# A change to a kernel

A Trainium2 kernel in Tile. Each change is traced through the code before it is run; then its result is given, and at the end why.

## The inputs

From the reference program:

~~~python
D_MODEL = 1024
BATCH = 1
SEQ = 512
DEPTH = 2
N_MIXERS = 2
EXPAND = 2
D_INNER = EXPAND * D_MODEL
CONV_WIDTH = 31
CONV_IN_PROJ = 3 * D_INNER
RET_HEADS = 4
RET_QK_DIM = D_MODEL // RET_HEADS
RET_V_DIM = D_INNER // RET_HEADS
RET_IN_PROJ = 2 * RET_HEADS * RET_QK_DIM + 2 * D_INNER
CHUNK = 128
ROPE_BASE = 10000.0
EPS = 1e-6
N_CONV_LAYERS = (DEPTH + 1) // 2
N_RET_LAYERS = DEPTH // 2
_first_inputs = first_inputs
_narrow_inputs = first_inputs
CTX_LEN = 256
GRID_W = 64
HEAD_DIM = 64
N_HEADS = 8
N_KV_HEADS = 2
GQA = N_HEADS // N_KV_HEADS
ATTN_WIDTH = N_HEADS * HEAD_DIM
KV_WIDTH = N_KV_HEADS * HEAD_DIM
WINDOW = 128
ATTN_BLOCK = 128
ATTN_SCALE = HEAD_DIM ** -0.5
CONV_WIDTH_2 = D_MODEL // 4
GM_WIDTH = D_MODEL // 4
GM_GROUPS = 4
GM_HEAD = GM_WIDTH // GM_GROUPS
MIX_WIDTH = ATTN_WIDTH + CONV_WIDTH_2 + GM_WIDTH
IN_WIDTH = ATTN_WIDTH + 2 * KV_WIDTH + 3 * CONV_WIDTH_2 + 2 * GM_WIDTH
N_GROUPS = 4
EXP_PER_GROUP = 8
TOP_K = 2
D_EXPERT = D_MODEL // 2
def setup_inputs(seed=0):
    out = dict(first_inputs(seed))
    for name, value in second_inputs(seed + 1).items():
        if name != "x":
            out[name + "_2"] = value
    return out
def setup_inputs(seed=0):
    import zlib
    import numpy as np
    out = dict(_drawn_inputs(seed))
    spreads = {}
    factors = {'attn_sink_2': 8.0, 'gm_bs_2': 8.0, 'b_rg_2': 5.139, 'b_re_2': 5.978}
    for name, (base, spread) in spreads.items():
        noise = np.random.default_rng([zlib.crc32(name.encode()), seed]).standard_normal(out[name].shape)
        drawn = base * np.exp(spread * noise) if base else spread * noise
        out[name] = __import__('jax').numpy.asarray(drawn.astype(out[name].dtype))
    for name, factor in factors.items():
        out[name] = (out[name] * factor).astype(out[name].dtype)
    return out
~~~

## The kernel

This version passes the check below. Parts that the changes do not touch are left out, as marked.

~~~python
import math
from collections import deque
from contextlib import ExitStack, contextmanager
import numpy as np
import concourse.bass as bass
import concourse.tile as tile
from concourse import mybir
from concourse._compat import with_exitstack
F32 = mybir.dt.float32
F32R = mybir.dt.float32r
BF16 = mybir.dt.bfloat16
I32 = mybir.dt.int32
# ... lines 13 to 17 left out
P = 128
D = 1024
S = 512
NT = S // P
KD = D // P
DI = 2048
KI = DI // P
TAPS = 31
RH = 4
EPS = 1e-6
HD = 64
NG, EPG = 4, 8
NE = NG * EPG
DEPTH = 3
# ... lines 32 to 38 stand in the diff
def const_arrays():
    c = {}
    c["ident"] = np.eye(P, dtype=np.float32)
    f = np.float32(10000.0) ** (-np.arange(P, dtype=np.float32) / np.float32(P))
    c["invf"] = f.astype(np.float32)[:, None]
    sel = np.zeros((P, 1), np.float32)
    sel[::32] = 1.0 / DI
    c["selmean"] = sel
    sel = np.zeros((P, 32), np.float32)
    sel[0::32, 0] = 1.0
    sel[1::32, 1] = 1.0
    c["selmod"] = sel
    p = np.arange(P, dtype=np.float64)[:, None]
    n = np.arange(S, dtype=np.float64)[None, :]
    dec = []
    for h in range(RH):
        g = 1.0 - 2.0 ** (-5.0 - h)
        dec.append(np.where(n >= p, g ** np.maximum(n - p, 0.0), 0.0) / 16.0)
    c["dec"] = np.concatenate(dec, 1).astype(np.float32)
    dd = np.arange(P) % HD
    fr = (np.float32(10000.0) ** (-np.arange(16, dtype=np.float32) / np.float32(16))).astype(np.float32)
    t = np.arange(S)
    pos = np.where((dd < 32)[:, None], (t // 64)[None, :], (t % 64)[None, :]).astype(np.float32)
    ang = (pos * fr[dd % 16][:, None]).astype(np.float32).astype(np.float64)
    c["rcos"] = np.cos(ang).astype(np.float32)
    c["rsin"] = np.sin(ang).astype(np.float32)
    rot = np.zeros((P, P), np.float32)
# ... lines 66 to 70 left out
    c["rot"] = rot
    i = np.arange(P)
    c["maskl"] = np.where(i[None, :] >= i[:, None], 0.0, -1e30).astype(np.float32)
    c["maskr"] = np.where(i[None, :] <= i[:, None], 0.0, -1e30).astype(np.float32)
    c["tri"] = (i[:, None] < i[None, :]).astype(np.float32)
    c["slot"] = np.tile((i % BS).astype(np.float32), (P, 1))
    c["slots"] = np.tile(i.astype(np.float32), (P, 1))
    e = np.arange(NE)[:, None]
    c["tab"] = np.tile((16 * e + np.arange(2)).reshape(-1).astype(np.float32), (P, 1))
# ... lines 80 to 86 stand in the diff
def const_layout():
    off, lay = 0, {}
    for k, a in const_arrays().items():
        lay[k] = (off, a.shape[1])
        off += a.shape[1]
    return lay, off
def const_pack():
    return np.ascontiguousarray(np.concatenate(list(const_arrays().values()), 1))
class Made:
# ... lines 96 to 101 left out
class Net:
    GAIN, NP = 0.7, 13
    def __init__(self, ctx, tc, aps):
# ... lines 105 to 107 left out
        self.cp = ctx.enter_context(tc.tile_pool(name="cp", bufs=1))
        self.ps = ctx.enter_context(tc.tile_pool(name="ps", bufs=8, space=PSUM))
        self.dp = ctx.enter_context(tc.tile_pool(name="dp", bufs=1, space=DRAM))
        self.ring = ctx.enter_context(tc.tile_pool(name="ring", bufs=4))
        lay, w = const_layout()
        self.clay = lay
        self.small = ctx.enter_context(tc.tile_pool(name="small", bufs=1))
        self.x = self.cp.tile([P, NT, D], F32, name="x")
        for t in range(NT):
            nc.sync.dma_start(self.x[:, t], aps["x"][0, t * P:(t + 1) * P])
        self.ident = self.const("ident", self.cp)
# ... lines 119 to 126 stand in the diff
        self.pre = {}
    def nm(self, s):
        self.n += 1
        return f"{s}_{self.n}"
    def const(self, key, pool, queue=None):
        o, w = self.clay[key]
        t = pool.tile([P, w], F32, name=f"c_{key}")
        (queue or self.nc.scalar).dma_start(t, self.a["consts"][:, o:o + w])
        return t
    def bank(self):
        return self.ps.tile([P, 512], F32, tag="ps", name=self.nm("ps"))
# ... lines 138 to 149 left out
    def rsqrt(self, v, n, eng=None):
        nc = self.nc
        eng = eng or nc.vector
        i = self.tmp.tile([P, n], I32, tag=f"rsi{n}", name=self.nm("rs"))
        h = self.tmp.tile([P, n], F32, tag=f"rsh{n}", name=self.nm("rs"))
        a = self.tmp.tile([P, n], F32, tag=f"rsa{n}", name=self.nm("rs"))
        nc.vector.tensor_scalar(i, v.bitcast(I32), 1, None, op0=ALU.logical_shift_right)
        nc.vector.tensor_scalar(i, i, -1.0, float(0x5F3759DF), op0=ALU.mult, op1=ALU.add)
# ... lines 158 to 168 left out
    def columns(self, vecs, pool, name):
# ... lines 170 to 178 left out
        nc.tensor.transpose(ps[:, :rows], r[:rows], self.ident[:rows, :rows])
# ... lines 180 to 182 left out
    def phase(self, name, pages):
# ... lines 184 to 187 left out
        st.callback(lambda old: self.__dict__.update(old), {k: self.__dict__.get(k) for k in ("tmp", "bc")})
        self.tmp = ent(self.tc.tile_pool(name="tmp_" + name, bufs=2))
        self.bc = ent(self.tc.tile_pool(name="bc_" + name, bufs=1))
# ... lines 191 to 193 left out
    def pieces(self, pool=None, first=None):
        left = [first] if first is not None else []
        def get(*shape):
# ... lines 197 to 201 left out
            return t.rearrange(f"p ({' '.join(names)}) -> p {' '.join(names)}", **dict(zip(names, shape)))
        return get
    def split(self, raw, dst=None):
        h, l = dst or (self.page("wh", F32R), self.page("wl", F32R))
        self.nc.scalar.copy(h, raw)
        self.nc.vector.tensor_tensor(l, raw, h.bitcast(F32), op=ALU.subtract)
        return h, l
    def rms_start(self, pool=None, slot=None):
        self.xn, self.xslot = {}, slot
# ... lines 211 to 215 left out
    def rms_T(self, gcol):
# ... lines 217 to 219 left out
        nc.vector.tensor_scalar(v, v, 1.0 / D, EPS, op0=ALU.mult, op1=ALU.add)
# ... lines 221 to 225 left out
        def make(k):
            ps = self.bank()
            c = (k % 4) * P
            for t in range(NT):
                nc.tensor.transpose(ps[:, t * P:(t + 1) * P], xn[t, k // 4][:, c:c + P], self.ident)
            h, l = self.page("hT", F32R), self.page("hT", F32R)
            nc.scalar.activation(h, ps, AF.Copy, scale=gcol[:, k:k + 1])
            nc.vector.scalar_tensor_tensor(l, ps, gcol[:, k:k + 1], h.bitcast(F32), op0=ALU.mult, op1=ALU.subtract)
            return h, l
        return Made(make)
    def mm3(self, out, sh, sl, mh, ml, first, last):
        mm = self.nc.tensor.matmul
        mm(out, lhsT=sh, rhs=mh, start=first, stop=False)
        mm(out, lhsT=sh, rhs=ml, start=False, stop=False)
        mm(out, lhsT=sl, rhs=mh, start=False, stop=last)
    def split_cols(self, w, k, js):
        nc, n = self.nc, len(js) * P
        raw = w[:, k].rearrange("p (q c) -> p q c", c=P)[:, js[0]:js[-1] + 1:js[1] - js[0]]
        if n <= 256:
            pg = self.page("w2", F32R)
# ... lines 246 to 250 left out
        nc.vector.tensor_tensor(view(l), raw, view(h).bitcast(F32), op=ALU.subtract)
# ... lines 252 to 257 left out
    def proj_cols(self, w, hT, done, groups=((0, 1), (2, 3)), then=None):
        cost = 0.06 + 0.54 * len(groups[0]) / 4
        for i, js in enumerate(groups):
            banks = [self.bank() for _ in js]
            for k in range(KD):
                hi, lo = hT(k)
                wh, wl = self.cols_parts(w, k, js)
                self.pre.pop((id(w), js, k))
                for n, b in enumerate(banks):
                    c = slice(n * P, (n + 1) * P)
                    self.mm3(b, wh[:, c], wl[:, c], hi, lo, k == 0, k == KD - 1)
# ... lines 269 to 274 left out
            for j, b in zip(js, banks):
                done(j, b)
    def proj_rows(self, parts, hT, banks, nk=KD, then=None):
        for k in range(nk):
            wh, wl = parts(k)
            hi, lo = hT(k)
            for t, b in enumerate(banks):
                s = slice(t * P, (t + 1) * P)
# ... lines 283 to 289 left out
    def load_w(self, src, pool=None):
        w = self.wslot(pool)
        self.nc.sync.dma_start(w, src.rearrange("(k p) f -> p k f", p=P))
        return w
    def out_proj(self, w, yT, after, between, late):
        nc = self.nc
        def parts(half):
            ws = [self.load_w(w[r * D:(r + 1) * D, half * 512:(half + 1) * 512]) for r in range(2)]
            def raw(k):
                if (half, k) == (1, 6):
# ... lines 300 to 305 left out
        for half in range(2):
            banks = [self.bank() for _ in range(NT)]
            self.proj_rows(pt[half], yT, banks, KI, None if half else pt[1])
            for t in range(NT):
                xs = self.x[:, t, half * 512:(half + 1) * 512]
                nc.vector.tensor_tensor(xs, xs, banks[t], op=ALU.add)
                after(t, half)
    def conv(self):
        nc, a = self.nc, self.a
        bc = self.bc
# ... lines 316 to 318 left out
        cols = self.columns([a["conv_norm"][0], a["conv_dw_b"][0], a["conv_ln_g"][0], a["conv_ln_b"][0],
                             a["ret_norm"][0]], self.cp, "cols")
# ... lines 321 to 326 left out
        dwT = bc.tile([P, KI, TAPS], F32, name="dwT")
        for q, dw in enumerate(dws):
            ps = self.bank()
            for i in range(4):
                nc.tensor.transpose(ps[:, i * 32:i * 32 + TAPS], dw[:TAPS, i * P:(i + 1) * P],
                                    self.ident[:TAPS, :TAPS])
            nc.vector.tensor_copy(dwT[:, q * 4:q * 4 + 4],
                                  ps[:, :128].rearrange("p (m k) -> p m k", k=32)[:, :, :TAPS])
        ones32 = bc.tile([P, 32], F32, name="ones32")
# ... lines 336 to 341 left out
        def statistics():
            for b, i in zip(sums, range(2)):
                for m, *r in squares:
                    g = m % 4
                    nc.tensor.matmul(b[32 * g:32 * g + 32], lhsT=ones32, rhs=r[i], start=m < 4, stop=m >= KI - 4,
                                     skip_group_check=True, tile_position=(0, 32 * g))
            squares.clear()
        def dwconv(m, u):
# ... lines 350 to 364 left out
            def last():
                c, sq = cs[m], self.page("sq")
# ... lines 367 to 373 left out
            aside = [(0.0, (lambda t=t: side(t))) for t in range(npool)]
# ... lines 375 to 396 left out
        def chunk(j):
# ... lines 398 to 400 left out
            for q, o in enumerate((1, 0)):
                src = w_in[:, o * DI + j * 256:o * DI + (j + 1) * 256]
# ... lines 403 to 424 left out
        part = [self.page("part") for _ in range(2)]
# ... lines 426 to 439 left out
        for q, src in enumerate((r, st[:, 0])):
# ... lines 441 to 509 left out
    def retention(self, cos, sin):
# ... lines 511 to 580 left out
                ss = self.tmp.tile([P, 1], F32, tag="vs", name=self.nm("vs"), bufs=4)
# ... lines 582 to 590 left out
        def finish(h, yT, then):
            for n in range(2):
                banks = [self.bank() for _ in range(NT)]
                self.proj_rows(wo(h)[n], yT, banks, 4, then if n else wo(h)[1])
                for t in range(NT):
                    xs = self.x[:, t, n * 512:(n + 1) * 512]
# ... lines 597 to 666 left out
    def scale_rows(self):
        g, b = self.vec(self.a["ln2_g_2"][0], self.spare[:2]), self.vec(self.a["ln2_b_2"][0], self.spare[2:])
        for h in range(2):
            for v in (g[h], b[h]):
                self.nc.gpsimd.tensor_scalar(v, v, ALPHA, None, op0=ALU.mult)
            for t in range(NT):
                xs = self.x[:, t, h * 512:(h + 1) * 512]
                self.nc.gpsimd.tensor_tensor(xs, xs, g[h], op=ALU.mult)
                self.nc.gpsimd.tensor_tensor(xs, xs, b[h], op=ALU.add)
    def vec(self, src, dst=None, queue=None):
# ... lines 677 to 736 left out
    def ada_load(self, n):
        for _ in range(min(n, len(self.ada_todo))):
            l, c = self.ada_todo.popleft()
            if c % 4 == 0:
# ... lines 741 to 743 left out
                src = self.a["b_ada_2"][l, c * 512:(c + 4) * 512].rearrange("(g f) -> g f", g=4)
# ... lines 745 to 752 left out
    def ada_chunk(self, l, c, w):
        nc, a = self.nc, self.a
        b = self.bank()
        for i in range(2):
            for g in range(4):
                k = 2 * g + i
                nc.tensor.matmul(b[32 * g:32 * g + 32], lhsT=self.cact[:, k], rhs=w[:, k], start=i == 0, stop=i == 1,
                                 skip_group_check=True, tile_position=(0, 32 * g))
        part = self.page("ada") if self.ada_slot is None else self.ada_slot[:, c % 4]
        nc.scalar.copy(part, b)
        self.ada_parts.append(part)
        if len(self.ada_parts) == 4:
# ... lines 765 to 768 left out
            for g in range(4):
                nc.tensor.matmul(b[32 * g:32 * g + 32], lhsT=self.selmod, rhs=self.ada_parts[g], start=True, stop=True,
                                 skip_group_check=True, tile_position=(0, 32 * g))
# ... lines 772 to 775 left out
    def bcast(self, src, pool=None, name="bcast", add=None):
# ... lines 777 to 801 left out
    def attn_consts(self, l):
        nc, bc, ld = self.nc, self.bc, self.ald
# ... lines 804 to 856 left out
    def attention(self, l, rows):
# ... lines 858 to 861 left out
        mm = nc.tensor.matmul
        lo64, hi64 = slice(0, HD), slice(HD, P)
        half = (lo64, hi64)
        nt = NT if last else NT + NC_
# ... lines 866 to 925 left out
        def gm_mix():
            for tp in range(nt // 2):
                b = self.bank()
                gv, gu = (d[tp].rearrange("p (t g d) -> p g t d", t=2, g=4) for d in (gvp, gup))
                bv = b.rearrange("p (g t d) -> p g t d", g=4, t=2)
# ... lines 931 to 1058 left out
        def cdone2(j, b):
            if j < 2:
                nc.scalar.copy(cc["c"][:, j * 256:(j + 1) * 256], b)
            else:
                c = slice((j - 2) * 256, (j - 1) * 256)
# ... lines 1064 to 1068 left out
        turned = []
        def done0(r, b):
            turned.append((r, rope(b)))
            if r % 2:
# ... lines 1073 to 1075 left out
                while turned:
                    r, t = turned.pop(0)
# ... lines 1078 to 1084 left out
        if not last:
            for n in range(NC_):
                units += [(qc, n, 0, 0, mixc, rp) for rp in range(2)]
            for rp in range(2):
                for i, m in enumerate(halves(L[:, 5 + rp])):
# ... lines 1090 to 1095 left out
        def scores(u, i):
            qs, n, lo, hi, _, rp = units[u]
            d, r, nl = st[u], 2 * rp + i, (hi - lo) * P
            tok = slice(n * P, (n + 1) * P)
            mx = small("mx", 2, 2)
            bl = {}
            for g in range(2 if nl else 0):
                b = bl[g] = self.bank()
                ks = slice(lo * P, hi * P)
                mm(b[:, :nl], lhsT=qs[r][g][:, tok], rhs=kk[g][:, ks], start=True, stop=False)
                marks = ([(0, "maskl")] if lo < n else []) + ([(nl - P, "maskr")] if hi > n + 1 else [])
                mm(b[:, :nl], lhsT=qs[r][g][:, tok], rhs=kl[g][:, ks], start=False, stop=not marks)
                for j, (o, m) in enumerate(marks):
                    mm(b[:, o:o + P], lhsT=self.identb, rhs=self.mask[m], start=False, stop=j == len(marks) - 1)
            b = self.bank()
            for g in range(2):
                c = slice(g * 256, (g + 1) * 256)
                mm(b[:, c], lhsT=qs[r][g][:, tok], rhs=kkc[g], start=True, stop=False)
                mm(b[:, c], lhsT=qs[r][g][:, tok], rhs=klc[g], start=False, stop=True)
# ... lines 1115 to 1120 left out
            def exponentials():
                pc = d["pc"][i] = pg("pc")
                for g in range(2):
                    bias = d["nm"][:, i, g:g + 1]
                    c = slice(g * 256, (g + 1) * 256)
# ... lines 1126 to 1140 left out
        def turn(u, j):
            d, nb = st[u], units[u][3] - units[u][2]
            b, t = self.bank(), pg("pT")
            for g in range(2):
                for i in range(2):
                    src = d["pl"][i, g][:, j * P:(j + 1) * P] if j < nb else \
                        d["pc"][i][:, g * 256 + (j - nb) * P:g * 256 + (j - nb + 1) * P]
                    nc.tensor.transpose(b[:, (2 * g + i) * P:(2 * g + i + 1) * P], src, self.ident)
            nc.vector.tensor_copy(t, b)
            return t
        def apply(u, j, t):
# ... lines 1152 to 1155 left out
            for g in range(2):
                vs = v[:, (lo + j) * P + g * HD:(lo + j) * P + (g + 1) * HD] if j < nb else \
                    vc[:, (j - nb) * P + g * HD:(j - nb) * P + (g + 1) * HD]
                mm(d["ob"][half[g], :256], lhsT=vs, rhs=t[:, g * 256:(g + 1) * 256], start=j == 0,
                   stop=j == nb + NC_ - 1, skip_group_check=True, tile_position=(0, g * HD))
        def finish(u):
            _, n, _, _, out, rp = units[u]
            d = st.pop(u)
            for i in range(2):
                c = slice(256 + i * P, 256 + (i + 1) * P)
                for g in range(2):
                    mm(d["ob"][half[g], c], lhsT=d["rs"][:, 2 * g + i:2 * g + i + 1].to_broadcast([P, HD]), rhs=self.ident, start=True, stop=True,
                       skip_group_check=True, tile_position=(0, g * HD))
# ... lines 1169 to 1182 left out
        for u in range(len(units)):
            nk = units[u][3] - units[u][2] + NC_
            more = u + 1 < len(units)
# ... lines 1186 to 1188 left out
            for j in range(nk):
                if j == o and more:
                    start(u + 1)
                    first = scores(u + 1, 0)
                ts.append(turn(u, j))
                if j == o + 1 and more:
                    first()
                    second = scores(u + 1, 1)
                if j == min(3, nk - 1) and more:
                    second()
                if j and more:
                    apply(u, j - 1, ts[j - 1])
            if not more:
                next(out)
            for j in range(nk - 1 if more else 0, nk):
                apply(u, j, ts[j])
            finish(u)
            if last:
# ... lines 1207 to 1210 left out
                if u >= 2:
                    next(vectors, None)
# ... lines 1213 to 1215 left out
            else:
# ... lines 1217 to 1220 left out
                next(vectors, None)
# ... lines 1222 to 1224 left out
            if u == len(units) - 2:
                deque(vectors)
                out = self.mix_out(l, mix, mixc)
                next(out)
        deque(out)
    def mod_vec(self, l, q, i):
        return self.mod[l][q, i * D:(i + 1) * D]
    def vectors(self, l):
        nc, a, bc = self.nc, self.a, self.bc
        qs = range(1 if l else 2)
        n = NG + NE
        self.ab = V = self.wslot(self.ring2)
        lg, lb = (self.vec(a[k][l], self.spare[2 * i:2 * i + 2], nc.gpsimd) for i, k in enumerate(("ln1_g_2", "ln1_b_2")))
# ... lines 1238 to 1250 left out
        c = r[:, P:]
        for i, v in enumerate((a["ln1_g_2"][l], a["ln1_b_2"][l])):
            nc.gpsimd.dma_start(r[8 * i:8 * i + 8, :P], v.rearrange("(k p) -> k p", p=P))
        for q in qs:
            nc.gpsimd.dma_start(r[16 + 16 * q:32 + 16 * q, :P], self.mod[l][q, 3 * D:5 * D].rearrange("(k p) -> k p", p=P))
        weights = lambda: self.page("wr")[:, :8 * n].rearrange("p (k n) -> p k n", n=n)
        wr, (bias, tri) = weights(), (lambda t: (t[:, :n], t[:, n:n + P]))(self.page("rb"))
        nc.gpsimd.dma_start(wr[:, :, 0:NG], a["w_rg_2"][l].rearrange("(k p) f -> p k f", p=P))
        nc.gpsimd.dma_start(wr[:, :, NG:], a["w_re_2"][l].rearrange("(k p) f -> p k f", p=P))
# ... lines 1260 to 1266 stand in the diff
        o = self.clay["tri"][0]
        nc.gpsimd.dma_start(tri, a["consts"][:, o:o + P])
        yield
        m = 16 + 16 * len(qs)
        b = self.bank()
        nc.tensor.transpose(b[:, :m], r[:m, :P], self.ident[:m, :m])
        nc.vector.tensor_copy(c[:, :m], b[:, :m])
        self.wq, self.cr = [], bc.tile([P, len(qs), n], F32, name="cr")
        cb = self.bank()
        for q in qs:
# ... lines 1277 to 1281 left out
            for k in range(KD):
                nc.tensor.matmul(cb[:, q * n:(q + 1) * n], lhsT=sh[:, k:k + 1].to_broadcast([P, P]), rhs=wr[:, k],
                                 start=k == 0, stop=k == KD - 1)
# ... lines 1285 to 1294 left out
    def load_out(self, l, half, pool):
        c = slice(half * 512, (half + 1) * 512)
# ... lines 1297 to 1307 left out
    def norm_add(self, t, h, b, gain, tail):
        nc = self.nc
        o, xs = self.page("o"), self.rows(t)[:, h * 512:(h + 1) * 512]
        nc.vector.tensor_tensor(o, b, gain, op=ALU.mult)
        (nc.vector if tail else nc.gpsimd).tensor_tensor(xs, xs, o, op=ALU.add)
        nc.vector.bn_stats(self.nst[:, t, h], xs)
    def norm_apply(self, ts, tail=False, eng=None):
# ... lines 1315 to 1317 left out
        s = slice(ts[0], ts[-1] + 1)
# ... lines 1319 to 1325 left out
        for i, t in enumerate(ts):
            for h in range(2):
                xs = self.rows(t)[:, h * 512:(h + 1) * 512]
                if tail and h:
                    nc.vector.tensor_scalar(xs, xs, r[:, i:i + 1], nm[:, i:i + 1], op0=ALU.mult, op1=ALU.add)
                else:
                    nc.scalar.activation(xs, xs, AF.Identity, scale=r[:, i:i + 1], bias=nm[:, i:i + 1])
    def mix_out(self, l, mix, mixc):
        nc = self.nc
        last = l == 1
        nt = NT if last else NT + NC_
        groups = [(0, 1), (2, 3)] if last else [(4, 5), (0, 1), (2, 3)]
        self.wq_start(l)
        self.hxd = self.dp.tile([nt * P * 2, 512], F32, name=f"hxd{l}")
        hv = self.hxd.rearrange("(t p h) f -> t h p f", p=P, h=2)
        n = NG + NE
        PH, PL = (self.wslot(dt=F32R) for _ in range(2))
        def part(k):
            x = self.split(mix.pop(k), (PH[:, k], PL[:, k]))
            if last:
                return (x,)
            cp = self.page("cp", F32R)
            return x, self.split(mixc.pop(k), (cp[:, :256], cp[:, 256:]))
        parts = Made(part)
# ... lines 1350 to 1355 left out
        def product(ts, banks, w, ks):
            for k in ks:
                wh, wl = w(k)
                for t, b in zip(ts, banks):
                    h, lo = parts(k)[t // NT]
                    s = slice(t % NT * P, (t % NT + 1) * P)
                    self.mm3(b, h[:, s], lo[:, s], wh, wl, k == order[0], k == order[-1])
        def add(ts, banks, half, tail):
            for t, b in zip(ts, banks):
                self.norm_add(t, half, b, self.g1[t // NT][half], tail)
        def expert_rows(ts):
            for t in ts:
                for h in range(2):
                    A, B = self.ab[:, 4 * (t // NT) + h], self.ab[:, 4 * (t // NT) + 2 + h]
                    g, xs = self.page("h2"), self.rows(t)[:, h * 512:(h + 1) * 512]
                    nc.vector.tensor_tensor(g, xs, A, op=ALU.mult)
                    nc.gpsimd.tensor_tensor(g, g, B, op=ALU.add)
                    nc.sync.dma_start(hv[t, h], g)
        def router(ts):
            for t in ts:
                for h in range(2):
                    b, x = self.bank(), self.page("xT")
                    for k in range(4):
                        nc.tensor.transpose(b[:, k * P:(k + 1) * P],
                                            self.rows(t)[:, (4 * h + k) * P:(4 * h + k + 1) * P], self.ident)
# ... lines 1381 to 1385 left out
        ts = [t for g in groups for t in g]
# ... lines 1387 to 1397 left out
        for i, ts in enumerate(groups):
# ... lines 1399 to 1414 left out
    def expert_tile(self):
# ... lines 1416 to 1420 left out
        if m < 2:
            src = a[("w1_2", "w3_2")[m]][l, e].rearrange("(k p) f -> p k f", p=P)
            dst, k = w, 4
        else:
            src = a["w2_2"][l, e].rearrange("(k p) f -> p k f", p=P)
            dst, k = w.rearrange("p (k n) f -> p k (n f)", n=2), 2
        for i in range(2):
            s = slice(i * k, (i + 1) * k)
            ld = self.nc.sync.dma_start(dst[:, s], src[:, s])
            self.loads.append(ld.ins)
            if len(self.loads) > DEPTH:
                dep = mybir.DependencyInfo(mybir.DependencyClass.Sync, mybir.DependencyReason.DATA)
                self.tc.add_manual_dep(ld.ins, self.loads[-DEPTH-1].name, dep, reason="queue depth")
        self.wt[e, m] = w
    def wq_start(self, l):
        self.wq_ = deque((l, e, m) for e in ORDER for m in range(3))
        self.wn, self.wt, self.loads = 0, {}, []
    def moe(self, l):
        nt = NT if l else NT + NC_
        tok = nt * P
        self.yd = self.dp.tile([tok * 4, 512], F32, name=f"yd{l}")
        with self.phase(f"ex{l}", 0):
            self.experts(l, nt)
    def route(self, l, nt):
        nc, bc = self.nc, self.bc
        tok, n = nt * P, NG + NE
        gate, rev = self.gate, self.rc["rev"]
        small = self.pieces()
        tl = lambda k, *sh: small(*sh)
        bro = lambda v, *sh: v.to_broadcast([P, *sh])
        tt, ts = nc.vector.tensor_tensor, nc.vector.tensor_scalar
        lg = tl("lg", nt, n)
        b = self.logits[:, :nt * n].rearrange("p (t n) -> p t n", n=n)
        for q in range(1 if l else 2):
            t = slice(0, NT) if q == 0 else slice(NT, nt)
            tt(lg[:, t], b[:, t], bro(self.cr[:, q:q + 1], lg[:, t].shape[1], n), op=ALU.add)
        g, e = lg[:, :, 0:NG], lg[:, :, NG:].rearrange("p t (g i) -> p t g i", g=NG)
        def first_max(v, n, k):
            m, o, w = tl(k + "m", nt), tl(k + "o", nt, n), tl(k + "w", nt)
            nc.vector.tensor_reduce(m, v, axis=AX.X, op=ALU.max)
            tt(o, v, bro(m[:, :, None], nt, n), op=ALU.is_equal)
            tt(o, o, bro(rev[:, None, :n], nt, n), op=ALU.mult)
            nc.vector.tensor_reduce(w, o, axis=AX.X, op=ALU.max)
            tt(o, o, bro(w[:, :, None], nt, n), op=ALU.is_equal)
            return m, o
        gm, og = first_max(g, NG, "g")
        pick, es = tl("pick", nt, NG, EPG), tl("es", nt, EPG)
        tt(pick, e, bro(og[:, :, :, None], nt, NG, EPG), op=ALU.mult)
# ... lines 1469 to 1472 left out
        oh = tl("oh", 2, nt, NE)
        for k, o in enumerate((o1, o2)):
            tt(oh[:, k].rearrange("p t (g i) -> p t g i", g=NG), bro(og[:, :, :, None], nt, NG, EPG),
               bro(o[:, :, None, :], nt, NG, EPG), op=ALU.mult)
        sb = self.pgp.tile([P, 1024], BF16, tag="pg", name=self.nm("sb"))[:, :(nt + 1) * NE]
        sb = sb.rearrange("p (t e) -> p t e", e=NE)
        nc.vector.memset(sb[:, nt], 0.0)
        tt(sb[:, :nt], oh[:, 0], oh[:, 1], op=ALU.add)
        b = self.bank()[:, :(nt + 1) * NE].rearrange("p (t e) -> p t e", e=NE)
        nc.tensor.matmul(b, lhsT=self.trib, rhs=sb, start=True, stop=False)
        for u in range(nt):
            nc.tensor.matmul(b[:, u + 1:], lhsT=self.oneb, rhs=sb[:, u:u + 1].to_broadcast([P, nt - u, NE]), start=False,
                             stop=u == nt - 1)
        rank = tl("rank", nt, NE)
        tt(rank, b[:, :nt], bro(self.rc["ecol"][:, None, :], nt, NE), op=ALU.add)
        nc.vector.tensor_copy(self.cnt, b[:, nt])
        place = self.place[:, :2 * nt]
        for k in range(2):
            tt(oh[:, k], oh[:, k], rank, op=ALU.mult)
# ... lines 1492 to 1511 stand in the diff
        tt(ge, g, bro(gm[:, :, None], nt, NG), op=ALU.subtract)
        tt(m2, m2, m1, op=ALU.subtract)
        nc.scalar.activation(ge, ge, AF.Exp)
        nc.scalar.activation(m2, m2, AF.Exp)
        nc.vector.tensor_reduce(gs, ge, axis=AX.X, op=ALU.add)
        ts(m1, m2, 1.0, None, op0=ALU.add)
        tt(m1, m1, gs, op=ALU.mult)
        nc.vector.reciprocal(gate[:, :nt, 0], m1)
        tt(gate[:, :nt, 1], gate[:, :nt, 0], m2, op=ALU.mult)
    def split_place(self, n, size):
        nc = self.nc
        place = self.place[:, :n]
        col, low = (self.tmp.tile([P, n], F32, tag=k, name=self.nm(k), bufs=1) for k in ("scol", "slow"))
        magic = 12582912.0
        ts = nc.vector.tensor_scalar
        ts(col, place, 1.0 / size, -0.5 * (size - 1) / size, op0=ALU.mult, op1=ALU.add)
        ts(col, col, magic, magic, op0=ALU.add, op1=ALU.subtract)
        nc.vector.scalar_tensor_tensor(low, col, -float(size), place, op0=ALU.mult, op1=ALU.add)
        return col, low
    def slot_lists(self, nt):
        nc = self.nc
        fp = mybir.dt.float16
        n, w = 2 * nt, 2 * NE
        slots, tab, val = self.rc["slot"], self.rc["tab"], self.big["val"][:, :n]
        col, low = self.split_place(n, BS)
        b = self.bank()[:, :w]
        sa, va = (self.pgp.tile([P, 1024], fp, tag="pg", name=self.nm("sva"))[:, :n * m].rearrange(
            "p (i s) -> p i s", i=n) for m in (BS, w))
        bro = lambda v, m: v[:, :, None].to_broadcast([P, n, m])
        tt = nc.vector.tensor_tensor
        tt(sa, slots[:, None, :BS].to_broadcast([P, n, BS]), bro(low, BS), op=ALU.is_equal)
        tt(va, tab[:, None].to_broadcast([P, n, w]), bro(col, w), op=ALU.is_equal)
        tt(va, va, bro(val, w), op=ALU.mult)
        for i in range(n):
            for q in range(P // BS):
                nc.tensor.matmul(b[q * BS:(q + 1) * BS], lhsT=sa[:, i], rhs=va[:, i], start=i == 0, stop=i == n - 1,
                                 skip_group_check=True, tile_position=(0, q * BS))
        return b
    def experts(self, l, nt):
        nc, tc, bc = self.nc, self.tc, self.bc
# ... lines 1552 to 1562 stand in the diff
        def lists():
            n, w, fp = 2 * nt, NE * nt, mybir.dt.float16
            ts = nc.vector.tensor_scalar
            col, low = self.split_place(n, P)
            v = self.bank()[:, :w]
            for i in range(n):
                sa = tmp.tile([P, P], fp, tag="sa", name=self.nm("sa"))
                va = tmp.tile([P, w], fp, tag="va", name=self.nm("va"))
                ts(sa, slots, low[:, i:i + 1], val[:, i:i + 1], op0=ALU.is_equal, op1=ALU.mult)
                ts(va.rearrange("p (e i) -> p e i", e=NE), tabs, col[:, i:i + 1], None, op0=ALU.is_equal)
                yield
                mm(v, lhsT=sa, rhs=va, start=i == 0, stop=i == n - 1)
            m = bc.tile([P, w], F32, name="lm")
            ts(m, v, 0.5, 1e6, op0=ALU.is_lt, op1=ALU.mult)
            nc.vector.scalar_tensor_tensor(sw, v, -1.0, m, op0=ALU.add, op1=ALU.add)
            ts(m, v, tok + 0.5, -float(tok), op0=ALU.is_ge, op1=ALU.mult)
            nc.vector.tensor_tensor(m, v, m, op=ALU.add)
            ts(gw, m, -1.0, 0.0, op0=ALU.add, op1=ALU.max)
        def gather(x, src, idx):
            nc.gpsimd.indirect_dma_start(out=x, out_offset=None, in_=src,
                                         in_offset=bass.IndirectOffsetOnAxis(ap=idx, axis=0),
                                         bounds_check=src.shape[0] - 1, oob_is_err=False)
        def scatter(y, dst, idx):
            nc.gpsimd.indirect_dma_start(out=dst, out_offset=bass.IndirectOffsetOnAxis(ap=idx, axis=0), in_=y,
                                         in_offset=None, bounds_check=dst.shape[0] - 1, oob_is_err=False)
        def new(tag, n, bufs):
            return tmp.tile([P, n], F32, tag=tag, name=self.nm(tag), bufs=bufs)
        def flip(x, n):
            b = self.bank()
# ... lines 1592 to 1605 stand in the diff
            sT = new("sT", 256, 1)
            vcopy(sT, flip(s, 2))
            b = self.bank()
            for k in range(4):
                o = (k % 2) * P + (k // 2) * BS
                for c in range(2):
                    mm(b[c * BS:(c + 1) * BS], lhsT=sT[:, o:o + BS], rhs=w2[:, 2 * k + c], start=k == 0, stop=k == 3,
                       skip_group_check=True, tile_position=(0, c * BS))
# ... lines 1614 to 1648 stand in the diff
            sT = new("wsT", 512, 1)
            vcopy(sT, flip(s, 4))
            y = new("wy", D, 1)
            for c in range(2):
                b = self.bank()
                for k in range(4):
                    mm(b, lhsT=sT[:, k * P:(k + 1) * P], rhs=part(2, 2 * k + c), start=k == 0, stop=k == 3)
                acopy(y[:, c * 512:(c + 1) * 512], b)
            return y
        def rows128(x, idx, part):
            xT = new("wxT", D, 1)
            vcopy(xT[:, :512], flip(x[:, :512], 4))
            acopy(xT[:, 512:], flip(x[:, 512:], 4))
# ... lines 1662 to 1711 stand in the diff
        residual = self.residual(l, nt)
        for p, e in enumerate(ORDER):
            with tc.high_priority():
                fetch(p + AHEAD)
# ... lines 1716 to 1753 stand in the diff
            if p == NE - 3:
                self.combine_start(l, nt)
    def residual(self, l, nt):
        nc = self.nc
        vs = [self.tmp.tile([P, 512], F32, tag=f"res{i}", name=self.nm("res"), bufs=1) for i in range(2)]
        for h in range(2):
            for v, k in zip(vs, ("ln1_g_2", "ln1_b_2")):
                nc.sync.dma_start(v, self.a[k][l, h * 512:(h + 1) * 512].partition_broadcast(P))
            yield
            for v in vs:
                nc.vector.tensor_scalar(v, v, ALPHA, None, op0=ALU.mult)
            for t in range(nt):
                yield
                xs = self.rows(t)[:, h * 512:(h + 1) * 512]
                op = nc.vector.tensor_tensor(xs, xs, vs[0], op=ALU.mult)
                dep = mybir.DependencyInfo(mybir.DependencyClass.Sync, mybir.DependencyReason.DATA)
                self.tc.add_manual_dep(op.ins, self.turned.name, dep, reason="one tile with each expert")
                nc.vector.tensor_tensor(xs, xs, vs[1], op=ALU.add)
    def combine_start(self, l, nt):
# ... lines 1773 to 1779 left out
        for t in range(nt):
            for k in range(2):
                self.diag[t, k] = d = dv[:, (2 * t + k) * P:(2 * t + k + 1) * P]
                nc.vector.tensor_scalar(d, self.ident, self.gate[:, t, k:k + 1], None, op0=ALU.mult)
        if not l:
            c = self.wslot(self.ring2)
            self.attn_loads(1, self.pieces(first=c.rearrange("p a b -> p (a b)")), nc.sync)
    def combine(self, l):
        nc, a = self.nc, self.a
        last = l == 1
        nt = NT if last else NT + NC_
        yv = self.yd.rearrange("(k t p h) f -> k t p h f", p=P, k=2, h=2)
        self.norm_start(nt)
        ys = {}
        for t0 in range(0, nt, 2):
            y = self.wslot()
            for i in range(2):
                for k in range(2):
                    c = slice(4 * i + 2 * k, 4 * i + 2 * k + 2)
# ... lines 1799 to 1803 left out
        for t0 in range(0, nt, 2):
# ... lines 1805 to 1814 left out
            for t in ts if last else ():
                for h in range(2):
                    lg, lb = (v[h] for v in self.ln2)
                    xs = self.rows(t)[:, h * 512:(h + 1) * 512]
                    nc.vector.tensor_tensor(xs, xs, lg, op=ALU.mult)
                    (nc.vector if h else nc.gpsimd).tensor_tensor(xs, xs, lb, op=ALU.add)
                    nc.sync.dma_start(a["out"][0, t * P:(t + 1) * P, h * 512:(h + 1) * 512], xs)
INS = ["x", "positions", "conv_norm", "conv_w_in", "conv_dw_w", "conv_dw_b", "conv_ln_g", "conv_ln_b", "conv_w_out",
       "ret_norm", "ret_w_in", "ret_w_out", "final_norm", "c_2", "ctx_2", "c_ctx_2", "w_ada_2", "b_ada_2", "w_in_2",
       "conv_w_2", "attn_sink_2", "gm_ws_2", "gm_bs_2", "w_out_2", "ln1_g_2", "ln1_b_2", "w_rg_2", "b_rg_2",
       "w_re_2", "b_re_2", "w1_2", "w3_2", "w2_2", "ln2_g_2", "ln2_b_2"]
@with_exitstack
def tile_net(ctx, tc, *aps):
    names = INS + ["consts", "out"]
    Net(ctx, tc, dict(zip(names, aps))).run()
def kernel(**inputs):
# ... lines 1831 to 1834 left out
    for name, a in [(n, inputs[n]) for n in INS] + [("consts", const_pack())]:
        a = np.ascontiguousarray(a)
        arrays[f"in_{name}_dram"] = a
        args.append(nc.dram_tensor(f"in_{name}_dram", a.shape, mybir.dt.from_np(a.dtype), kind="ExternalInput").ap())
    args.append(nc.dram_tensor("out_0_dram", (1, S, D), F32, kind="ExternalOutput").ap())
# ... lines 1840 to 1843 left out
~~~

## The check

Each version is built for the chip and then run in the instruction-level simulator with its race detector on. The run must end, and the outputs must be finite and agree with the reference within bounds. A version can fail by a data race, a semaphore race, a deadlock, NaN or inf, wrong values, a read of memory that it has not written, or a refusal by the build. The simulator fills memory that was never written with NaN and refuses most reads of bytes that still belong to an earlier tile. Tile gives a tile its slot at its first write; tiles of one tag take their slots in the order in which the code first writes them, while other ready work may be reordered; a deadlock over slots is found when the kernel is built.

## Change 1, to the kernel above

~~~diff
--- before.py
+++ after.py
@@ -32,7 +32,6 @@
 PAGES = 23
 ORDER = [g * EPG + i for i in range(EPG) for g in range(NG)]
 BS = 64
-QS = 32
 NC_ = 2
 ALPHA = 4.0 ** 0.25
 FP16 = mybir.dt.float16
@@ -80,7 +79,6 @@
     c["tabs"] = np.tile((8 * e + np.arange(NT + NC_)).reshape(-1).astype(np.float32), (P, 1))
     c["val"] = (i[:, None] + 1 + P * np.arange(2 * (NT + NC_))).astype(np.float32)
     c["half"] = (i // BS).astype(np.float32)[:, None]
-    c["quart"] = np.stack([i // QS, i // QS - 4], 1).astype(np.float32)
     c["ecol"] = np.tile(1024.0 * np.arange(NE, dtype=np.float32), (P, 1))
     c["rev"] = np.tile(np.arange(8, 0, -1, dtype=np.float32), (P, 1))
     return c
@@ -119,8 +117,7 @@
         self.ctx_t = self.cp.tile([P, NC_, D], F32, name="ctx_t")
         self.gate = self.cp.tile([P, NT + NC_, 2], F32, name="gate")
         self.place = self.cp.tile([P, 2 * (NT + NC_)], F32, name="place")
-        self.lists = [self.cp.tile([P, 2 * NE], I32, name=f"list{k}") for k in range(2)]
-        self.quads = [self.cp.tile([P, NE], I32, name=f"quad{k}") for k in range(2)]
+        self.lists = self.cp.tile([P, NE], I32, name="list0"), self.cp.tile([P, 2 * NE], I32, name="list1")
         self.cnt = self.cp.tile([P, NE], I32, name="cnt")
         self.bg = deque()
         self.credit, self.gain = 0.0, 0.65
@@ -1260,7 +1257,7 @@
         nc.gpsimd.dma_start(bias[:, 0:NG], a["b_rg_2"][l].partition_broadcast(P))
         nc.gpsimd.dma_start(bias[:, NG:n], a["b_re_2"][l].partition_broadcast(P))
         self.rc, small = {}, self.pieces()
-        for k, w in (("slot", P), ("tab", 2 * NE), ("half", 1), ("quart", 2), ("ecol", NE), ("rev", 8)):
+        for k, w in (("slot", P), ("tab", 2 * NE), ("half", 1), ("ecol", NE), ("rev", 8)):
             o = self.clay[k][0]
             self.rc[k] = t = small(w)
             nc.gpsimd.dma_start(t, a["consts"][:, o:o + w])
@@ -1492,20 +1489,17 @@
         nc.vector.tensor_reduce(place, oh.rearrange("p k t e -> p (k t) e"), axis=AX.X, op=ALU.add)
         v = self.slot_lists(nt)
         half = self.rc["half"]
-        m, f = tl("lm", 2 * NE), tl("lf", 2 * NE)
-        ts(m, v, tok + 0.5, float(tok), op0=ALU.is_ge, op1=ALU.mult)
-        tt(f, v, m, op=ALU.subtract)
-        ts(f, f, -1.0, 0.0, op0=ALU.add, op1=ALU.max)
-        ts(self.lists[0], f, 2.0, half, op0=ALU.mult, op1=ALU.add)
+        m, f, u = tl("lm", 2 * NE), tl("lf", NE), tl("lu", NE)
+        first, second = (v.rearrange("p (e i) -> p e i", i=2)[:, :, i] for i in range(2))
+        nc.vector.tensor_copy(f, first)
+        tt(u, second, f, op=ALU.subtract)
+        nc.vector.scalar_tensor_tensor(f, u, half, f, op0=ALU.mult, op1=ALU.add)
+        ts(u, f, tok + 0.5, float(tok), op0=ALU.is_ge, op1=ALU.mult)
+        tt(u, f, u, op=ALU.subtract)
+        ts(f, f, 0.5, 1e6, op0=ALU.is_lt, op1=ALU.mult)
+        nc.vector.scalar_tensor_tensor(self.lists[0], u, -1.0, f, op0=ALU.add, op1=ALU.add)
         ts(m, v, 0.5, 1e6, op0=ALU.is_lt, op1=ALU.mult)
         tt(m, m, v, op=ALU.add)
-        b = self.bank()
-        for k, src in enumerate((f, m)):
-            first = src.rearrange("p (e i) -> p e i", i=2)[:, :, 0]
-            for q in range(P // QS):
-                nc.tensor.matmul(b[q * QS:(q + 1) * QS, k * NE:(k + 1) * NE], lhsT=self.ident[:, :QS], rhs=first,
-                                 start=True, stop=True, skip_group_check=True, tile_position=(0, q * QS))
-            ts(self.quads[k], b[:, k * NE:(k + 1) * NE], 4.0, self.rc["quart"][:, k:k + 1], op0=ALU.mult, op1=ALU.add)
         ts(m, m, -1.0, 2.0, op0=ALU.add, op1=ALU.mult)
         ts(self.lists[1], m, half, None, op0=ALU.add)
         ge, gs = tl("ge", nt, NG), tl("gs", nt)
@@ -1552,11 +1546,9 @@
         tmp = self.tmp
         tok, hxd, yd, cnt = nt * P, self.hxd, self.yd, self.cnt
         gidx, sidx = self.lists
-        gq, sq = self.quads
         mm = nc.tensor.matmul
         vcopy, acopy = nc.vector.tensor_copy, nc.scalar.copy
         hw, yw = (d.rearrange("(n h) f -> n (h f)", h=2) for d in (hxd, yd))
-        hq, yq = (d.rearrange("n (h f) -> (n h) f", h=2) for d in (hxd, yd))
         slots, val = self.big["slots"], self.big["val"][:, :2 * nt]
         tabs = self.big["tabs"].rearrange("p (e i) -> p e i", e=NE)[:, :, :nt]
         gw, sw = (bc.tile([P, NE * nt], I32, name=k) for k in ("gw", "sw"))
@@ -1592,14 +1584,16 @@
             for k in range(n):
                 nc.tensor.transpose(b[:, k * P:(k + 1) * P], x[:, k * P:(k + 1) * P], self.ident)
             return b[:, :n * P]
-        def narrow(xT, w1, w3, w2):
+        def narrow(xT, i, w1, w3, w2, aside=iter(())):
             hs = [self.bank(), self.bank()]
+            tok = slice(i * BS, (i + 1) * BS)
             for h, w in zip(hs, (w1, w3)):
                 for k in range(KD):
-                    o = (k % 4) * P + (k // 4) * BS
                     for c in range(2):
-                        mm(h[c * BS:(c + 1) * BS, 0:256], lhsT=xT[:, o:o + BS], rhs=w[:, k, c * 256:(c + 1) * 256],
+                        mm(h[c * BS:(c + 1) * BS, 0:256], lhsT=xT[:, k, tok], rhs=w[:, k, c * 256:(c + 1) * 256],
                            start=k == 0, stop=k == KD - 1, skip_group_check=True, tile_position=(0, c * BS))
+                    next(aside, None)
+            deque(aside, 0)
             s = new("s", 256, 1)
             nc.scalar.activation(s, hs[0][:, :256], AF.Silu)
             nc.vector.tensor_tensor(s, s, hs[1][:, :256], op=ALU.mult)
@@ -1614,35 +1608,11 @@
             y = new("y", 512, 2)
             acopy(y, b)
             return y
-        def slim(xT, w1, w3, w2):
-            hs = [self.bank(), self.bank()]
-            for h, w in zip(hs, (w1, w3)):
-                for k in range(KD):
-                    o = (k % 2) * P + (k // 2) * QS
-                    for c in range(4):
-                        mm(h[c * QS:(c + 1) * QS, 0:P], lhsT=xT[:, o:o + QS], rhs=w[:, k, c * P:(c + 1) * P],
-                           start=k == 0, stop=k == KD - 1, skip_group_check=True, tile_position=(0, c * QS))
-            s = new("s", 256, 1)[:, :P]
-            nc.scalar.activation(s, hs[0][:, :P], AF.Silu)
-            nc.vector.tensor_tensor(s, s, hs[1][:, :P], op=ALU.mult)
-            sT = new("sT", 256, 1)[:, :P]
-            vcopy(sT, flip(s, 1))
-            b = self.bank()
-            for k in range(4):
-                for c in range(4):
-                    mm(b[c * QS:(c + 1) * QS, 0:256], lhsT=sT[:, k * QS:(k + 1) * QS],
-                       rhs=w2[:, 2 * k + c // 2, (c % 2) * 256:(c % 2 + 1) * 256], start=k == 0, stop=k == 3,
-                       skip_group_check=True, tile_position=(0, c * QS))
-            y = new("y", 512, 2)[:, :256]
-            acopy(y, b[:, :256])
-            return y
-        def broad(xT, part, aside=iter(())):
+        def broad(xT, part):
             hs = [self.bank(), self.bank()]
             for m, h in enumerate(hs):
                 for k in range(KD):
                     mm(h, lhsT=xT[:, k * P:(k + 1) * P], rhs=part(m, k), start=k == 0, stop=k == KD - 1)
-                    next(aside, None)
-            deque(aside, 0)
             s = new("ws", 512, 1)
             nc.scalar.activation(s, hs[0], AF.Silu)
             nc.vector.tensor_tensor(s, s, hs[1], op=ALU.mult)
@@ -1662,50 +1632,27 @@
             scatter(broad(xT, part), yw, idx)
         col = lambda t, e, i, n: t[:, e * n + i:e * n + i + 1]
         AHEAD = 2
-        xs, xT, vs = {}, {}, {}
+        xg = [bc.tile([P, D], F32, name=f"xg{i}") for i in range(AHEAD + 1)]
+        for x in xg:
+            nc.gpsimd.memset(x, 0.0)
+        xT, vs = {}, {}
         def fetch(p):
             if p < NE:
                 e = ORDER[p]
-                xs[e] = [new(f"xg{q}", 512, AHEAD + 1) for q in range(2)]
                 vs[e] = nc.values_load(cnt[0:1, e:e + 1], min_val=0, max_val=tok)
-                if p < AHEAD:
-                    for i in range(2):
-                        gather(xs[e][i], hxd, col(gidx, e, i, 2))
-                else:
-                    with tc.If(vs[e] > QS) as cmp:
-                        gather(xs[e][0], hxd, col(gidx, e, 0, 2))
-                        with tc.If(vs[e] > BS):
-                            gather(xs[e][1], hxd, col(gidx, e, 1, 2))
-                    with cmp.Else():
-                        gather(xs[e][0][:, :256], hq, col(gq, e, 0, 1))
+                gather(xg[p % (AHEAD + 1)], hw, col(gidx, e, 0, 1))
         def prepare(p):
             if p < NE:
-                e = ORDER[p]
-                xT[e] = new("xT", 512, 2)
-                self.turned = vcopy(xT[e], flip(xs[e][0], 4)).ins
-        def merge(xa, xb):
-            both = new("wxT", D, 1)
-            bv = both.rearrange("p (h k q s) -> p q k h s", h=2, k=4, q=2)
-            bf = flip(xb, 4).rearrange("p (k h s) -> p k h s", k=4, h=2)
-            af = xa.rearrange("p (k h s) -> p k h s", k=4, h=2)
-            for h in range(2):
-                vcopy(bv[:, 0, :, h], af[:, :, h])
-                acopy(bv[:, 1, :, h], bf[:, :, h])
-            return both
+                x = xg[p % (AHEAD + 1)]
+                xT[p] = new("xT", D, 2)
+                acopy(xT[p][:, :512], flip(x[:, :512], 4))
+                self.turned = vcopy(xT[p][:, 512:], flip(x[:, 512:], 4)).ins
         def block(x, e, i, part):
             idx = [tmp.tile([P, 1], I32, tag=f"idx{k}", name=self.nm("idx")) for k in range(2)]
             for k in range(2):
                 vcopy(idx[k], (gw, sw)[k][:, bass.ds(e * nt + i, 1)])
             gather(x, hw, idx[0])
             rows128(x, idx[1], part)
-        def streamed(e):
-            def part(m, i):
-                k, c = (i, 0) if m < 2 else (i // 2, i % 2)
-                src = self.a[("w1_2", "w3_2", "w2_2")[m]][l, e]
-                t = new("y", 512, 2)
-                nc.sync.dma_start(t, src[k * P:(k + 1) * P, c * 512:(c + 1) * 512])
-                return t
-            return part
         for p in range(AHEAD):
             fetch(p)
         prepare(0)
@@ -1716,38 +1663,21 @@
             prepare(p + 1)
             w = [self.wt.pop((e, m)) for m in range(3)]
             part = lambda m, i, w=w: w[m][:, i]
-            v, xa, xb = vs.pop(e), xT.pop(e), xs.pop(e)[1]
-            if p == 0:
-                scatter(broad(merge(xa, xb), part, lists()), yw, col(sw, e, 0, nt))
-                many = v
-            else:
-                with tc.If(v > BS) as cmp:
-                    x2 = [new(f"wx{i}", D, 1) for i in range(2)]
-                    with tc.If(v > 2 * BS):
-                        for i in range(2):
-                            gather(x2[i], hw, col(gw, e, 1 + i, nt))
-                    scatter(broad(merge(xa, xb), part), yw, col(sw, e, 0, nt))
-                    with tc.If(v > 2 * BS):
-                        rows128(x2[0], col(sw, e, 1, nt), part)
-                        with tc.If(v > 4 * BS):
-                            rows128(x2[1], col(sw, e, 2, nt), part)
-                            with tc.If(v > 6 * BS):
-                                with tc.For_i(3, (v + 2 * BS - 1) // (2 * BS), 1) as i:
-                                    block(x2[0], e, i, part)
-                with cmp.Else():
-                    if p < AHEAD:
-                        scatter(narrow(xa, *w), yd, col(sidx, e, 0, 2))
-                    else:
-                        with tc.If(v > QS) as few:
-                            scatter(narrow(xa, *w), yd, col(sidx, e, 0, 2))
-                        with few.Else():
-                            scatter(slim(xa, *w), yq, col(sq, e, 0, 1))
-            if p == 1:
-                first = ORDER[0]
-                with tc.If(many > 2 * BS):
-                    x = new("wx0", D, 1)
-                    with tc.For_i(1, (many + 2 * BS - 1) // (2 * BS), 1) as i:
-                        block(x, first, i, streamed(first))
+            v, x = vs.pop(e), xT.pop(p).rearrange("p (k s) -> p k s", k=KD)
+            scatter(narrow(x, 0, *w, lists() if p == 0 else iter(())), yd, col(sidx, e, 0, 2))
+            with tc.If(v > BS, preferred_fallthrough_block=False):
+                more = new("wx", D, 1)
+                with tc.If(v > 2 * BS, preferred_fallthrough_block=False):
+                    gather(more, hw, col(gw, e, 1, nt))
+                scatter(narrow(x, 1, *w), yd, col(sidx, e, 1, 2))
+                with tc.If(v > 2 * BS, preferred_fallthrough_block=False):
+                    rows128(more, col(sw, e, 1, nt), part)
+                    with tc.If(v > 4 * BS, preferred_fallthrough_block=False):
+                        gather(more, hw, col(gw, e, 2, nt))
+                        rows128(more, col(sw, e, 2, nt), part)
+                        with tc.If(v > 6 * BS, preferred_fallthrough_block=False):
+                            with tc.For_i(3, (v + 2 * BS - 1) // (2 * BS), 1) as i:
+                                block(more, e, i, part)
             while self.wq_ and self.wn < 3 * (p + 1) + 8:
                 self.expert_tile()
             next(residual, None)
~~~

### Trace

1. The hunks in order.
- `QS`, the constant `quart` and its `rc` load go; later constant offsets shift.
- `self.lists[0]` becomes `[P, NE]` I32, `lists[1]` stays `[P, 2*NE]`; `self.quads` goes.
- `route`: `lists[0]` is rebuilt from `v` (PSUM) through `f`, `u`; the quad matmuls and their bank go.
- `experts`: `gq`, `sq`, `hq`, `yq` go.
- `narrow` takes `i` and `aside` and reads `xT[:, k, tok]`.
- `slim` goes; `broad` loses `aside`.
- `xg`: three `bc` tiles `[P, D]`, memset on GpSimd; `fetch` gathers from `hw` unconditionally; `prepare` makes `xT` of width D with two PSUM banks; `merge`, `streamed` go.
- Main loop: `narrow(x, 0)` always, then nested `tc.If` blocks with the new keyword `preferred_fallthrough_block=False` and one tile `more` (tag `wx`).

2. Constants. `const_layout` recomputes offsets from `const_arrays`. No printed line still names `quart`, `QS` or `quads`. Closed for the printed code.

3. Content of `v`. `place = 1024*e + rank`. `split_place(n, 64)` gives `col = 16e + rank//64` and `low = rank%64`. `tab` holds `16e + {0,1}`. The matmul loop writes `b[0:64]` and `b[64:128]` from the same operands, so `v[p, 2e+i]` is `val` of slot `64i + p%64` of expert e, or 0 when empty. `val = p+1+128j`, with j over `(k t)`: token+1 for k=0, token+1+tok for k=1.

4. New `lists[0]`. `f = first`, `u = second - f`, `f = u*half + f`. With `half = p//64`, partition p takes `first` below 64 and `second` from 64, that is slot p. Then `u = tok` where `f >= tok+0.5`, and `u = f - u` is token+1. `f` becomes 1e6 when empty. `lists[0] = u - 1 + f`. With tok=768: val 5 gives 4; val 773 gives 4; val 768 gives 767; val 0 gives 999999. `hw` has tok rows of D, so the index is a token row. All values are below 2^24.

5. Legality of these instructions. The Trainium skill, PSUM — Partial Sum Buffer, allows a VectorE instruction at most one tensor input from PSUM. `tensor_copy(f, first)` has one; `tt(u, second, f)` has one. The rest read SBUF on all 128 partitions from partition 0. `m` is first written by `ts(m, v, 0.5, 1e6...)`, a line kept, before `tt(m, m, v)` reads it. `f` and `u` are written before they are read. The `small` pieces shrink from 128 to 128 columns in total (64+32+32), unchanged. No fault.

6. Do skipped gather rows leave unwritten bytes? Index 999999 exceeds `bounds_check=src.shape[0]-1`, with `oob_is_err=False`. The old list clamped empty slots with `max 0`; the new one does not, so rows may go unwritten. `nc.gpsimd.memset(x, 0.0)` covers each `xg` tile fully before any gather. Stale rows afterwards hold zeros or an earlier expert's finite rows of `hxd`. These are `bc` tiles with distinct names, so the bytes never pass to another tile within the phase. Do stale rows leak? `flip` is a transpose; after it each slot is a column of `lhsT` and feeds only its own output partition. The scatter index of an empty slot is `(1e6-1)*2+half`, out of bounds and dropped. The memset closes the suspicion.

7. Rotation of `xg`. Before the loop: `fetch(0)` to xg0, `fetch(1)` to xg1, `prepare(0)` reads xg0. p=0: `fetch(2)` to xg2, `prepare(1)` reads xg1. p=1: `fetch(3)` to xg0, whose reader `prepare(0)` was traced earlier. p=15: `fetch(17)` to xg2, `prepare(16)` reads xg1. p=29: `fetch(31)` to xg1, `prepare(30)` reads xg0. p=30: no fetch, `prepare(31)` reads xg1. In every trip the reader precedes the overwrite in trace order on the same tile, so Tile draws the dependency. `high_priority` changes order only among ready work. Memset and gather are on one tile as well.

8. `xT` layout and slots. `flip(x[:, :512], 4)` puts feature chunk k at columns `k*128 + slot`; the second half holds chunks 4 to 7. The view `p (k s)` with k=8 gives `x[:, k, 64i:64i+64]` as `lhsT` of 128×64, matching `w[:, k]`. Output partition `c*64+s` holds slot `64i+s`, columns `c*256`. The rest of `narrow` is unchanged and yields half c of the row in partitions `c*64..`; `lists[1][:, 2e+i] = (val-1)*2 + half` addresses that half in `yd`. Tag `xT` has 2 slots: `xT[p+1]` needs the release of `xT[p-1]`, last read in the If of trip p-1, which needs nothing from trip p. The two evacuations use separate banks; `self.turned` is still set in each trip but the last.

9. `lists()` inside `narrow` at p=0. There are 16 `next` calls and n = 12 or 8 yields; further calls finish the generator, and `deque(aside, 0)` drains it. Its accumulator `v` is its own bank, so its `start` clears nothing in `hs`. Within `hs`, c=0 and c=1 write partitions 0–63 and 64–127, different quadrants, independent by the same PSUM page. `gw` and `sw` are written outside any If, before the If of p=0 reads them. Banks live at once: 2+1, then 2, plus prepare's 2, under 8.

10. Coverage by count. v=40: `narrow(0)` only. v=100: `narrow(0)`, `narrow(1)`. v=200: also block 1 of `gw` (slots 128–255). v=300: `4*BS = 256` exceeded, block 2. v=400: `For_i(3, 4)`, block 3. Every slot is computed once and scatter rows are distinct. Expert 0 now runs in trip 0 with resident weights `w`, which replaces `streamed`. `gw` is clamped by `max 0`, so `more` is fully written.

11. Tiles across If blocks. `more` is written under one `v > 2*BS` block and read under another with the same condition; the old `x2` did this. New is the second gather into `more` after `rows128` read it: same tile, traced later, in a nested If, ordered by Tile. Tags `s`, `sT` (1 slot) and `y` (2 slots) are now taken outside the If and again inside it. The outer `s`, `sT` are released by outer readers that need nothing from the If; the outer `y` leaves one slot free. No cycle forms.

12. The keyword `preferred_fallthrough_block`. The signature of `tc.If` is not printed and the Trainium skill does not say; no finding rests on it.

13. Space per partition. Old: xg0 and xg1 6×2 KiB = 12, `xT` 4, `wx0`/`wx1` 8: 24 KiB. New: `xg` 3×4 = 12, `xT` 8, `wx` 4: 24 KiB. `cp` shrinks by 384 bytes. No growth.

14. Removed blocks. `merge`, `slim`, `streamed` and the conditional fetches carried no manual waits. `values_load` remains, about three values live.

15. Weighing. No printed line produces a fault. The riskiest new access is the transpose of `xg` rows that the bounds-checked gather skips; `nc.gpsimd.memset(x, 0.0)` closes it. Left open are the unprinted If keyword and the build's slot handling around If blocks. The version is expected to pass.

Verdict before the run: it passes the check (chance of passing: 80 in 100).

### Result

The version passed the check. It also gave the right result on a Trainium2 chip.

## Why change 1 passed

A near version deadlocked:

~~~text
DeadlockException: Deadlock detected!
Tile wx_2120_11308 (needed by I-11307, BassTileConditionalBlock from kernel.py::1675) is waiting for a slot of tag 'wx' of pool 'tmp_ex0' (bufs=1); all of that tag's slots are held by wx_2101_11188.
If the tiles on a line above must be live at the same time, raise bufs= for their tag or give some of them another tag.
  line 1771, in kernel: with tile.TileContext(nc) as tc:
~~~

From that version to this one:

~~~diff
--- before.py
+++ after.py
@@ -1674,10 +1674,9 @@
                     rows128(more, col(sw, e, 1, nt), part)
                     with tc.If(v > 4 * BS, preferred_fallthrough_block=False):
-                        more = new("wx", D, 1)
                         gather(more, hw, col(gw, e, 2, nt))
                         rows128(more, col(sw, e, 2, nt), part)
                         with tc.If(v > 6 * BS, preferred_fallthrough_block=False):
                             with tc.For_i(3, (v + 2 * BS - 1) // (2 * BS), 1) as i:
-                                block(new("wx", D, 1), e, i, part)
+                                block(more, e, i, part)
             while self.wq_ and self.wn < 3 * (p + 1) + 8:
                 self.expert_tile()
~~~

The easiest break is tag `wx`, which has one slot: `more = new("wx", D, 1)`. The tile is created in the `v > BS` block and read by `rows128(more, ...)` inside `tc.If(v > 2 * BS)`, which encloses the deeper blocks.

The near version took `wx` again under `v > 4 * BS` and in the `For_i`. The message gives the rule: with `bufs=1`, `wx_2120_11308` waits for the slot that `wx_2101_11188` holds. The conditional block it names is the `v > 4 * BS` one. The holder is the first `more` of the same expert: `nm` numbers names in turn, and `narrow` (7) and `rows128` with `broad` (11) take the 18 numbers between 2101 and 2120. That tile is likely released only once the enclosing `v > 2 * BS` If ends, while the `v > 4 * BS` If inside it waits for the slot.

This version takes `wx` once per expert. The second `gather(more, ...)` and `block(more, e, i, part)` reuse that tile, so no nested block waits for a `wx` slot that an enclosing If still holds.

The one-slot tags `wxT`, `ws`, `wsT` and `wy` are also retaken in nested blocks. They are likely safe because each is created and last read in one block, before the nested If.

The other risk is `xg` rows left unwritten: an empty slot has index 999999, beyond `bounds_check`. `nc.gpsimd.memset(x, 0.0)` covers those rows; no run without it is shown.

The trace in hindsight. The forecast was right. Steps 6 and 11 decided it: the memset over `xg`, and the single `more` tile with no slot cycle. Step 11 saw the reuse but did not test a second `wx` tile, and it leaned on "the old `x2` did this". The last step ranked `xg` above the slot risk that the near version met.

Steps 2, 5 and 9 rested partly on left-out lines: other constant users, `pieces`, other live banks. Step 6 assumed that out-of-bounds rows are skipped. The pass settles the doubt of step 12, since the build accepts `preferred_fallthrough_block`, and settles slot handling around these If blocks. The separate chip run gave the right result.

To carry over. When a change restructures nested `tc.If` blocks, list each `bufs=1` tag taken inside them. Check whether an earlier tile of that tag, created in an outer block, is used within the If that encloses the new allocation.
